# A change to a kernel

A Trainium2 kernel in raw Bass. Each change is traced through the code before it is run; then its result is given, and at the end why.

## The inputs

From the reference program:

~~~python
D_MODEL = 1024
BATCH = 1
SEQ = 256
DEPTH = 2
HGRN_HEADS = 8
HGRN_EXPAND = 128
HGRN_VDIM = 128
HGRN_KEY_WIDTH = HGRN_HEADS * HGRN_EXPAND
HGRN_VAL_WIDTH = HGRN_HEADS * HGRN_VDIM
HGRN_SCALE = HGRN_EXPAND ** -0.5
CHUNK = 64
F_MIN = 1e-6
CONV_CH = D_MODEL
CONV_K = 3
D_FF = 2816
N_EXPERTS = 8
TOP_K = 2
EPS = 1e-6
N_DENSE = (DEPTH + 1) // 2
N_MOE = DEPTH // 2
IN_SPLITS = (HGRN_KEY_WIDTH, HGRN_KEY_WIDTH, HGRN_VAL_WIDTH, HGRN_VAL_WIDTH,
             CONV_CH, CONV_CH, CONV_CH, D_MODEL, D_MODEL)
IN_WIDTH = sum(IN_SPLITS)
DEPTH_2 = 4
N_MIXERS = 3
N_HYENA = (DEPTH_2 + 2) // 3
N_ATTN = (DEPTH_2 + 1) // 3
N_POOL = DEPTH_2 // 3
HY_ORDER = 2
HY_SHORT = 3
HY_EMB = 33
HY_BANDS = (HY_EMB - 1) // 2
HY_FW = 64
HY_INNER = 2
HY_TARGET = 1e-2
HY_FAST_PCT = 0.3
HY_SLOW_PCT = 1.5
HY_MIN_DECAY = math.log(HY_TARGET) / HY_SLOW_PCT
HY_MAX_DECAY = math.log(HY_TARGET) / HY_FAST_PCT
HEAD_DIM = 64
N_HEADS = D_MODEL // HEAD_DIM
N_KV = N_HEADS // 4
WINDOW = 128
def setup_inputs(seed=0):
    out = dict(first_inputs(seed))
    for name, value in second_inputs(seed + 1).items():
        if name != "x":
            out[name + "_2"] = value
    return out
def setup_inputs(seed=0):
    import zlib
    import numpy as np
    out = dict(_drawn_inputs(seed))
    spreads = {}
    factors = {'lower_bounds': 3.55,
     'norm_mix_2': 2.992,
     'hy_b_in_2': 4.079,
     'hy_conv_b_2': 3.91,
     'hy_f_b1_2': 3.917,
     'hy_f_freq_2': 8.0,
     'at_q_gain_2': 8.0,
     'at_k_gain_2': 8.0,
     'at_sink_2': 8.0,
     'pl_b_2': 3.997,
     'pl_scale_2': 38.231,
     'norm_ffn_2': 4.029,
     'hy_b_out_2': 4.496,
     'rel_table_2': 3.459}
    for name, (base, spread) in spreads.items():
        noise = np.random.default_rng([zlib.crc32(name.encode()), seed]).standard_normal(out[name].shape)
        drawn = base * np.exp(spread * noise) if base else spread * noise
        out[name] = jnp.asarray(drawn.astype(out[name].dtype))
    for name, factor in factors.items():
        out[name] = (out[name] * factor).astype(out[name].dtype)
    return out
~~~

## The kernel

This version passes the check below. Parts that the changes do not touch are left out, as marked.

~~~python
import math
from contextlib import ExitStack, nullcontext
import numpy as np
import concourse.bass as bass
from concourse import mybir
F32 = mybir.dt.float32
F32R = mybir.dt.float32r
I32 = mybir.dt.int32
U8 = mybir.dt.uint8
ALU = mybir.AluOpType
ACT = mybir.ActivationFunctionType
AX = mybir.AxisListType
D = 1024
L = 256
T8 = 8
# ... lines 16 to 21 left out
BUF = 2048
# ... lines 23 to 33 left out
    at, out = 0, {}
# ... lines 35 to 40 left out
SEMAPHORES = (
    "mm",
    "act",
# ... lines 44 to 50 stand in the diff
class Book:
    def __init__(self, sem):
        self.sem, self.when, self.bank_of, self.before = sem, {}, {}, {}
        self.restart(True)
    def restart(self, counting=False):
        self.counting = counting
        self.count = dict.fromkeys(self.sem, 0)
        self.turn, self.held, self.owner = 0, set(), [None] * 8
        self.panels = dict.fromkeys(("pe", "act", "dve"), 0)
        self.fed = dict.fromkeys(("act", "dve"), 0)
    def up(self, name, *event):
        self.count[name] += 1
        if event:
            self.when[event] = (self.sem[name], self.count[name])
        return self.sem[name], 1
    def land(self, name, *event):
        self.count[name] += 16
        if event:
            self.when[event] = (self.sem[name], self.count[name])
        return self.sem[name], 16
    def note(self, name, *event):
        self.when[event] = (self.sem[name], self.count[name])
    def at(self, *event):
        assert event in self.when or self.counting, event
        return self.when.get(event) or (None, 0)
    def own(self, name):
        return self.sem[name], self.count[name]
# ... lines 78 to 82 left out
        self.before[group], self.owner[b] = self.owner[b], group
# ... lines 84 to 87 left out
class Blank:
# ... lines 89 to 91 left out
    reciprocal = memset = dma_start = wait_ge = copy_predicated = tensor_reduce = tensor_tensor_scan = op
# ... lines 93 to 97 left out
class Memory:
# ... lines 99 to 102 left out
        self.HX = sb("HX", [128, 2, T8, L], F32R)
        self.HXP = nc.alloc_sbuf_tensor_at("HXP", [128, 2 * BUF], F32, offset=nc.sbuf_base - 8 * BUF)
# ... lines 105 to 108 left out
        self.ident = sb("ident", [128, 128])
        self.ones = sb("ones", [128, 128])
# ... lines 111 to 114 left out
        self.small = sb("small", [128, 256])
        self.qkg = sb("qkg", [128, 2])
        self.hsb = sb("hsb", [128, L])
# ... lines 118 to 128 left out
        self.rs = sb("rs", [128, L])
# ... lines 130 to 134 left out
    def buf(self, i, n=1):
        return self.work[:, i * BUF:(i + n) * BUF]
    def buf8(self, i):
        return self.buf(i).rearrange("p (t n) -> p t n", t=T8)
# ... lines 139 to 158 left out
        for part in (1, 0, 2, 4, 6, 5, 7, 3, 8):
# ... lines 160 to 176 left out
    for part in (4, 0, 5, 1, 2, 3):
# ... lines 178 to 186 left out
def sp_panels(e, k, m, panels, i0, i1):
    for i in range(i0, i1):
# ... lines 189 to 191 left out
        for off, kt, n, src in panels[i]:
            dst = m.raw[:, r, off:off + kt * n].rearrange("p (k n) -> p k n", k=kt)
# ... lines 194 to 233 left out
def pe_take(e, k, m, *group):
    b = k.bank(*group)
    if k.before[group]:
        e.wait_ge(*k.at("free", *k.before[group]))
    return m.psum[b]
# ... lines 239 to 242 left out
def ps(k, m, *group):
    return m.psum[k.bank_of.get(group, 0)]
# ... lines 245 to 255 left out
def pe_gemm(e, k, m, s, name, x, cols, fresh=None, after=None):
    for j in cols:
        i = pe_panel(e, k, m)
        w = weights(m, i, 8, 256)
        o = pe_take(e, k, m, "g", s, name, j)
        pe_weights_still(e, k, o[:, 0:L], w, 0, x, 0, 8, 0, fresh=fresh)
        fresh = None
        pe_weights_still(e, k, o[:, L:2 * L], w, 128, x, 0, 8, 0).then_inc(*k.up("mm", "g", s, name, j))
        k.note("mm", "used", i)
        if after:
            after(j)
# ... lines 267 to 283 left out
    e.activation(rstd, rstd, ACT.Exp, scale=-0.5).then_inc(*k.up("act", "rstd", s))
# ... lines 285 to 304 left out
def dve_scale(e, k, m, s, c, h, rstd, gain):
    e.wait_ge(*k.at("rstd", s))
    e.wait_ge(*k.at("x", s, c))
    e.scalar_tensor_tensor(h[:, c, :], m.X[:, c, :], gain(c), rstd, ALU.mult, ALU.mult).then_inc(*k.up("dve", "h", s, c))
def low_part(e, k, m, s, c, h, engine):
    e.wait_ge(*k.at("hh", s, c))
    hi = m.HX[:, 0, c, :].bitcast(F32)
    e.tensor_tensor(m.HX[:, 1, c, :], h[:, c, :], hi, ALU.subtract).then_inc(*k.up(engine, "hx", s, c))
# ... lines 313 to 321 left out
def act_ahead(e, k, m, s, c0, n, nxt):
    if nxt:
        dst, gain = nxt
# ... lines 325 to 328 left out
def dve_ahead(e, k, m, s, c0, n, nxt):
    if nxt:
        dst, gain = nxt
# ... lines 332 to 371 left out
        half = slice(64 * h, 64 * h + 64)
# ... lines 373 to 379 left out
    for half in range(2):
# ... lines 381 to 393 left out
def dve_begin(e, k, m, panels):
    lo = m.par[:, COLS["lower_bounds"]:COLS["lower_bounds"] + 16]
    l0, l1 = lo[:, 0:8], lo[:, 8:16]
# ... lines 397 to 402 left out
    for half in range(2):
# ... lines 404 to 434 left out
        mm = pe_weights_still(e, k, o[:, L:2 * L], halves[h], 128, m.HX, 0, 4, 4 * h, first=h == 0, final=h == 1)
# ... lines 436 to 461 left out
    for i, (name, half) in enumerate(STEPS):
# ... lines 463 to 523 left out
def act_hgrn(e, k, m, panels, s, last, l, nxt):
# ... lines 525 to 567 left out
    for i, (name, half) in enumerate(STEPS):
# ... lines 569 to 636 left out
    for j in range(4):
        act_panel(e, k, m, panels)
        if l == 1:
            dst, x, gain = routed_rows(m, 2 * j)
# ... lines 641 to 643 left out
def dve_hgrn(e, k, m, panels, s, last, l, nxt):
# ... lines 645 to 679 left out
    for i, (name, half) in enumerate(STEPS):
# ... lines 681 to 695 left out
        if i <= 7:
            for q4 in range(4):
# ... lines 698 to 700 left out
                dst = m.buf(7)[:, q4 * 512:(q4 + 1) * 512].rearrange("p (a n) -> p a n", a=4)
                mk = m.masks[:, i, :].unsqueeze(1).to_broadcast([128, 4, 128])
                src = ps(k, m, "sc", s, i, q4)[:, :].rearrange("p (a n) -> p a n", a=4)
# ... lines 704 to 732 left out
    for j in range(4):
        ga, gb = m.buf(10)[:, j * 512:j * 512 + 512], m.buf(1)[:, j * 512:j * 512 + 512]
# ... lines 735 to 743 left out
def dve_out(e, k, m, panels, s, nxt):
    for j in range(4):
        dve_panel(e, k, m, panels)
        dve_add_x(e, k, m, s, "out", j)
        if s == "hgrn1":
            dst, x, gain = routed_rows(m, 2 * j + 1)
# ... lines 750 to 754 left out
def dve_conv(e, k, m, s, l, cs):
    vp = conv_rows(m)
    for c in cs:
        o, cc = m.buf8(5)[:, c, :], m.buf8(6)[:, c, :]
# ... lines 759 to 774 left out
    n, lo, up, (pv, gv, qv, kv) = level_views(m, i)
# ... lines 776 to 809 left out
def pe_ffn(e, k, m, s, last, after=None):
# ... lines 811 to 835 left out
def act_ffn(e, k, m, panels, s, last, nxt, after=None, sums=True):
# ... lines 837 to 850 left out
        for part in range(3):
# ... lines 852 to 860 left out
def dve_ffn(e, k, m, panels, s, last, nxt, after=None):
# ... lines 862 to 878 left out
        for part in range(3):
# ... lines 880 to 891 left out
def pool_features(e, k, m, a, s):
    zt, fwt, fwi, hx, u, n, bias4 = feature_views(m)
# ... lines 894 to 897 left out
    for f in range(2):
        rows = slice(64 * f, 64 * f + 64)
# ... lines 900 to 902 left out
        src = ((a["hy_f_b1_2"][f], 0), (a["hy_f_bi_2"][f, 0], 1), (a["hy_f_bi_2"][f, 1], 2), (a["hy_f_freq_2"][f], 3))
# ... lines 904 to 906 left out
def pe_feature(e, k, m, st):
    zt, fwt, fwi, hx, u, n, bias4 = feature_views(m)
# ... lines 909 to 916 left out
def dve_feature(e, k, m, st):
    zt, fwt, fwi, hx, u, n, bias4 = feature_views(m)
# ... lines 919 to 934 left out
def act_feature(e, k, m, st):
    zt, fwt, fwi, hx, u, n, bias4 = feature_views(m)
# ... lines 937 to 957 left out
def pe_moe(e, k, m, s, last):
# ... lines 959 to 979 left out
    ms, upper = v["masks"], v["upper"]
# ... lines 981 to 988 left out
    for x in range(8):
# ... lines 990 to 1006 left out
        for j in range(11):
# ... lines 1008 to 1011 left out
            for c in range(2):
                for kk in range(2):
                    t = 2 * j + kk
                    cs = slice(c * 512, c * 512 + 512)
# ... lines 1016 to 1028 left out
def pe_expert_block(e, k, m, o, G, i, j, *event):
    n, kt = (512, 4) if j < 5 else (256, 8)
    xs = slice(i * 128, i * 128 + 128)
    for half in range(8 // kt):
# ... lines 1033 to 1040 left out
        if last:
            mm.then_inc(*k.up("mm", *event))
# ... lines 1043 to 1054 left out
def pe_gather(e, k, m, v, s, p):
    for t in range(8):
        o = pe_take(e, k, m, "ga", s, p, t)
        if t == 0:
            e.wait_ge(*k.at("places", s, p))
            e.wait_ge(*k.at("tx", s))
        for part in range(2):
# ... lines 1062 to 1064 left out
        i.then_inc(*k.up("mm", "ga", s, p, t))
# ... lines 1066 to 1071 left out
def pe_scatter(e, k, m, v, s, p):
    e.wait_ge(*k.at("free", "sgt", s, p))
    for c2 in range(4):
        e.wait_ge(*k.at("y", s, 2 * p + 1, c2 // 2))
        o = pe_take(e, k, m, "back", s, p, c2)
        for c in range(2):
            ch = 2 * c2 + c
# ... lines 1079 to 1082 left out
def act_router_in(e, k, m, a):
    w = a["router_w"][0].rearrange("(k p) e -> p k e", p=128)
    e.dma_start(moe_views(m)["rw"], w).then_inc(*k.land("misc_in", "router"))
def act_moe(e, k, m, a, panels, s, last):
    v = moe_views(m)
    e.wait_ge(*k.at("x", last, 0))
    e.dma_start(v["iota"], a["c_iota"][0, :].partition_broadcast(128)).then_inc(*k.land("misc_in"))
    e.dma_start(v["upper"], a["c_upper"]).then_inc(*k.land("misc_in", "moe consts"))
    e.activation(m.small[:, 192:193], m.epst[:, 0:1], ACT.Ln).then_inc(*k.up("act"))
# ... lines 1092 to 1094 left out
    for c4 in range(2):
        for j in range(2):
            e.wait_ge(*k.at("ht", s, j, c4))
            hi = v["TX"][0][:, j, c4 * 512:c4 * 512 + 512]
            e.activation(hi, ps(k, m, "ht", s, j, c4)[:, :], ACT.Copy, scale=m.rst[:, j:j + 1]).then_inc(*k.up("act", "txh", s, j, c4))
    e.wait_ge(*k.at("ex", s))
    e.activation(v["ex"], v["ex"], ACT.Exp).then_inc(*k.up("act", "exp", s))
    flag = crowded_flag(e, k, m)
    act_gather(e, k, m, v, s, 0)
# ... lines 1104 to 1110 stand in the diff
                if half == (1 if j < 5 else 0):
                    n = hidden_width(j)
# ... lines 1113 to 1115 left out
                    elif x:
# ... lines 1117 to 1122 left out
                act_gather(e, k, m, v, s, p + 1)
        for j in range(11):
# ... lines 1125 to 1130 stand in the diff
            e.wait_ge(*k.at("ey", s, x, c))
            e.activation(v["Y"][:, i, c * 512:c * 512 + 512], ps(k, m, "ey", s, x, c)[:, :], ACT.Copy).then_inc(
# ... lines 1133 to 1135 left out
def act_turn_hidden(e, k, m, s, x, j):
# ... lines 1137 to 1140 left out
    src = ps(k, m, "tr", s, x, j)[:, 0:n].rearrange("p (a n) -> p a n", n=128)
    act_high(e, k, m, m.HT[0][:, 4 * j:4 * j + n // 128, :], src, "hidh", s, x, j)
def act_gather(e, k, m, v, s, p):
    G = m.GT[p % 2]
    for t in range(8):
        e.wait_ge(*k.at("ga", s, p, t))
        if p >= 2 and t == 0:
            e.wait_ge(*k.at("gt free", s, p - 2))
        e.activation(G[:, t, :, :], ps(k, m, "ga", s, p, t)[:, :].rearrange("p (a n) -> p a n", a=2), ACT.Copy).then_inc(
# ... lines 1150 to 1154 left out
    e.activation(v["SGT"][p % 2], ps(k, m, "sgt", s, p)[:, :].rearrange("p (e n) -> p e n", e=2), ACT.Copy).then_inc(
        *k.up("act", "free", "sgt", s, p))
def dve_moe(e, k, m, panels, s, last):
    v = moe_views(m)
    e.wait_ge(*k.at("route", last))
    e.tensor_copy(v["across"], ps(k, m, "route", last)[0:8, 0:L]).then_inc(*k.up("dve", "free", "route", last))
# ... lines 1161 to 1179 left out
    e.tensor_tensor(v["lg"], v["lg"], v["tmp"], ALU.add).then_inc(*k.up("dve"))
    first_max(v["m2"], v["oh2"])
    e.wait_ge(*k.own("dve"))
    e.tensor_tensor(v["msk"], v["oh1"], v["oh2"], ALU.add).then_inc(*k.up("dve", "msk", s))
    e.tensor_tensor(v["ex"], v["m2"], v["m1"], ALU.subtract).then_inc(*k.up("dve"))
    e.wait_ge(*k.at("msk", s))
    e.tensor_scalar(v["rk"], v["msk"], -1000.0, 1000.0, ALU.mult, ALU.add).then_inc(*k.up("dve"))
    for c4 in range(2):
        for j in range(2):
            e.wait_ge(*k.at("txh", s, j, c4))
            cs = slice(c4 * 512, c4 * 512 + 512)
            hi = v["TX"][0][:, j, cs].bitcast(F32)
            e.scalar_tensor_tensor(v["TX"][1][:, j, cs], ps(k, m, "ht", s, j, c4)[:, :], m.rst[:, j:j + 1], hi, ALU.mult, ALU.subtract).then_inc(
# ... lines 1193 to 1197 left out
    e.tensor_tensor(v["rk"], v["rk"], o[:, 0:16].rearrange("p (j e) -> p j e", j=2), ALU.add).then_inc(*k.up("dve", "free", "rank", s))
# ... lines 1199 to 1251 left out
def dve_turn_hidden(e, k, m, s, x, j):
    e.wait_ge(*k.at("hidh", s, x, j))
    n = hidden_width(j)
    src = ps(k, m, "tr", s, x, j)[:, 0:n].rearrange("p (a n) -> p a n", n=128)
# ... lines 1256 to 1297 left out
def sp_crowded(e, k, m, a):
    for x in range(8):
        panels = a["c_experts"][x]
        for j in range(11):
            for half in range(2):
# ... lines 1303 to 1305 left out
                if j < 10:
                    for k4 in range(2):
                        src = panels[4 * (j // 2) + 2 * half + k4].rearrange("p (k n) -> p k n", k=4)
# ... lines 1309 to 1313 left out
        for j in range(4):
            for n, (k0, k1) in enumerate(((0, 8), (8, 16), (16, 22))):
# ... lines 1316 to 1321 left out
                for k2 in range(k0 // 2, k1 // 2):
                    src = panels[22 + k2].rearrange("p (k n) -> p k n", k=2)
                    e.dma_start(crowded_weights(m, 0, k1 - k0)[:, 2 * k2 - k0:2 * k2 - k0 + 2, :],
                                src[:, :, 256 * j:256 * j + 256]).then_inc(*k.land("o_w1", "o y in", x, j, n))
def pe_crowded(e, k, m):
    gb, hid, so, part = crowded_views(m)
# ... lines 1328 to 1365 left out
def act_crowded(e, k, m):
    gb, hid, so, part = crowded_views(m)
    for p in range(4):
        e.wait_ge(*k.at("o gb", p))
        e.activation(gb[:, 2 * p:2 * p + 2, :], m.psum[p][:, :], ACT.Copy).then_inc(*k.up("o_act", "o rows"))
# ... lines 1371 to 1376 left out
def dve_crowded(e, k, m):
    gb, hid, so, part = crowded_views(m)
# ... lines 1379 to 1382 left out
    for x in range(8):
# ... lines 1384 to 1389 left out
        for j in range(4):
            e.wait_ge(*k.at("o y", x, j, 2))
            for c in range(2):
                e.wait_ge(*k.own("o_dve"))
                e.tensor_tensor(part, m.psum[4 + 2 * (j % 2) + c][:, 0:L], gb[:, x, :], ALU.mult).then_inc(*k.up("o_dve"))
                e.wait_ge(*k.own("o_dve"))
                X = m.X[:, 2 * j + c, :]
                e.tensor_tensor(X, X, part, ALU.add).then_inc(*k.up("o_dve", "o x", x, j))
# ... lines 1398 to 1400 left out
def crowded(e, k, m, flag, path, *args):
    with e.If(flag > 0):
        for name in ("mm", "act", "dve", "pool"):
            e.wait_ge(*k.at("places filled", name))
        path(e, k, m, *args)
# ... lines 1406 to 1464 stand in the diff
        e.wait_ge(*k.at("cv", s, 20 + 3 * c))
    else:
        e.wait_ge(*k.at("z", s, 0, 2 * c + 1))
# ... lines 1468 to 1474 stand in the diff
    e.wait_ge(*k.at("free", "zt", s, o_, 1, c))
    for fr in range(2):
        for part in range(2):
            o = pe_take(e, k, m, "zf", s, o_, fr, c, part)
            for j in range(2):
                mm = e.matmul(o[:, :], dft[:, part, j, fr * 128:fr * 128 + 128],
                              m.buf(0)[:, j * 1024 + c * 512:j * 1024 + c * 512 + 512], start=j == 0, stop=j == 1)
            mm.then_inc(*k.up("mm", "zf", s, o_, fr, c, part))
def pe_back(e, k, m, s, o_, c):
    dft = dft_view(m)
    Y = (m.buf(9), m.buf(10))
    e.wait_ge(*k.at("Y part", s, o_, 2 * c + 1, 1))
    for c2 in (2 * c, 2 * c + 1):
        o = pe_take(e, k, m, "zi", s, o_, c2)
        for i in range(2):
            ch = 2 * c2 + i
            for n4 in range(4):
                fr, part = divmod(n4, 2)
                mm = e.matmul(o[:, i * L:(i + 1) * L], Y[part][:, fr * 1024 + ch * 128:fr * 1024 + ch * 128 + 128],
# ... lines 1494 to 1501 stand in the diff
    pe_forward(e, k, m, s, 0, 1)
    pe_back(e, k, m, s, 0, 0)
# ... lines 1504 to 1507 left out
    pe_forward(e, k, m, s, 1, 1)
    pe_back(e, k, m, s, 1, 0)
# ... lines 1510 to 1527 stand in the diff
        if o_ == 0:
            e.wait_ge(*k.at("cv", s, 23))
        else:
            e.wait_ge(*k.at("zf", s, 0, 1, c, 1))
        e.activation(m.buf(0)[:, j * 1024 + c * 512:j * 1024 + c * 512 + 512], ps(k, m, "zt", s, o_, j, c)[:, :],
                     ACT.Copy).then_inc(*k.up("act", "free", "zt", s, o_, j, c))
def act_bias_z(e, k, m, s, f, o_, c):
    z = m.buf8(6)
    e.wait_ge(*k.at("zt", s, o_, 1, c))
    for ch in range(4 * c, 4 * c + 4):
        e.activation(z[:, ch, :], z[:, ch, :], ACT.Copy, scale=m.col("hy_f_bias_2", 16 * f + 8 * o_ + ch)).then_inc(
# ... lines 1539 to 1561 stand in the diff
        e.wait_ge(*k.at("pads", s))
        e.wait_ge(*k.own("act"))
        for i in range(2):
            c = 2 * j + i
            e.activation(m.buf8(4 + c // 8)[:, c % 8, :], pp[c][:, 0:L], ACT.Identity, bias=m.col("hy_conv_b_2", 24 * f + c),
# ... lines 1567 to 1574 left out
    for c in range(8):
        e.wait_ge(*k.at("z", s, 1, c // 2))
        act_high(e, k, m, m.HX[:, 0, c, :], m.buf8(6)[:, c, :], "zh", s, c)
# ... lines 1578 to 1606 stand in the diff
        sl = slice(fr * 1024 + c * 512, fr * 1024 + c * 512 + 512)
        kr, ki = m.buf(KR[o_])[:, sl], m.buf(KI[o_])[:, sl]
        yr, yi, m0, m1 = products(m, n, sl)
        e.wait_ge(*k.at("zf", s, o_, fr, c, 1))
        re, im = (ps(k, m, "zf", s, o_, fr, c, part)[:, :] for part in range(2))
        if n >= 2:
            e.wait_ge(*k.at("Y part", s, o_, n - 2, 1))
        elif o_:
            e.wait_ge(*k.at("Y part", s, 0, n + 2, 1))
# ... lines 1616 to 1619 left out
        e.tensor_tensor(yi, re, ki, ALU.mult).then_inc(*k.up("dve", "free", "zf", s, o_, fr, c, 0))
        e.tensor_tensor(m1, im, kr, ALU.mult).then_inc(*k.up("dve", "free", "zf", s, o_, fr, c, 1))
# ... lines 1622 to 1625 left out
def dve_back(e, k, m, s, o_, c):
    z, gate, rn = m.buf8(6), m.buf8(4 + o_), scale_columns(m, o_)
    for c2 in (2 * c, 2 * c + 1):
        e.wait_ge(*k.at("zi", s, o_, c2))
        o = ps(k, m, "zi", s, o_, c2)
        for i in range(2):
            ch = 2 * c2 + i
            e.wait_ge(*k.at("zb", s, o_, ch))
            e.scalar_tensor_tensor(z[:, ch, :], o[:, i * L:(i + 1) * L], rn[:, ch:ch + 1], z[:, ch, :], ALU.mult, ALU.add).then_inc(
                *k.up("dve"))
        k.note("dve", "free", "zi", s, o_, c2)
# ... lines 1637 to 1652 stand in the diff
            w = [m.col("hy_conv_w_2", (f * 3 + t) * 24 + c) for t in range(3)]
            e.wait_ge(*k.at("tap", s, c))
            e.scalar_tensor_tensor(o, pp[c][:, 1:L + 1], w[1], o, ALU.mult, ALU.add).then_inc(*k.up("dve"))
            e.wait_ge(*k.own("dve"))
            e.scalar_tensor_tensor(o, pp[c][:, 2:L + 2], w[2], o, ALU.mult, ALU.add).then_inc(*k.up("dve", "cv", s, c))
    for o_ in range(2):
# ... lines 1659 to 1666 left out
    for j in range(4):
# ... lines 1668 to 1670 left out
        for i in range(2):
            ch = 2 * j + i
            e.scalar_tensor_tensor(m.X[:, ch, :], o[:, i * L:(i + 1) * L], m.col("hy_b_out_2", 8 * f + ch), m.X[:, ch, :],
                                   ALU.add, ALU.add).then_inc(*k.up("dve", "x", s, ch))
        k.note("dve", "free", "g", s, "out", j)
# ... lines 1676 to 1700 stand in the diff
            yr, yi, m0, m1 = products(m, n, slice(fr * 1024 + c * 512, fr * 1024 + c * 512 + 512))
            e.wait_ge(*k.at("products", s, o_, n, 0))
            e.tensor_tensor(yr, yr, m0, ALU.subtract).then_inc(*k.up("pool"))
            e.wait_ge(*k.at("products", s, o_, n, 1))
            e.tensor_tensor(yi, yi, m1, ALU.add).then_inc(*k.up("pool", "Y part", s, o_, n, 1))
def attn_small(m):
    return [m.small[:, 16 + 32 * i:48 + 32 * i].rearrange("p (j h) -> p j h", j=2) for i in range(4)]
# ... lines 1708 to 1715 left out
def pe_attn(e, k, m, s, last):
# ... lines 1717 to 1732 left out
    def turned(g):
# ... lines 1734 to 1812 left out
def act_attn(e, k, m, a, panels, s, last, nxt):
# ... lines 1814 to 1834 left out
    def exps(g):
        e.wait_ge(*k.at("less", s, g))
        hs = slice(4 * g, 4 * g + 4)
# ... lines 1838 to 1843 left out
    def turned(g):
# ... lines 1845 to 1890 left out
def dve_attn(e, k, m, panels, s, last, nxt):
# ... lines 1892 to 1903 left out
    def softmax(g):
        hs = slice(4 * g, 4 * g + 4)
# ... lines 1906 to 1919 left out
    def turned(g):
        hs = slice(4 * g, 4 * g + 4)
# ... lines 1922 to 1930 left out
    def values(g):
        hs = slice(4 * g, 4 * g + 4)
# ... lines 1933 to 1975 left out
def pe_pooling(e, k, m, s, last):
# ... lines 1977 to 1993 left out
    Z, A = pool_views(m)
    e.wait_ge(*k.at("windows"))
    for g in range(4):
        o = pe_take(e, k, m, "g", s, "out", g)
        e.wait_ge(*k.at("z", s, g))
        for i in range(2):
            ch = 2 * g + i
# ... lines 2001 to 2008 left out
def act_pooling(e, k, m, a, panels, s, last, nxt):
    Z, A = pool_views(m)
# ... lines 2011 to 2029 left out
def dve_pooling(e, k, m, panels, s, last, nxt):
    Z, A = pool_views(m)
# ... lines 2032 to 2041 left out
    for g in range(4):
# ... lines 2043 to 2046 left out
        e.tensor_scalar(y[:, c, :], ps(k, m, "g", s, "out", g)[:, L:2 * L], m.col("pl_b_2", c), m.col("pl_scale_2", c),
                        ALU.add, ALU.mult).then_inc(*k.up("dve", "free", "g", s, "out", g))
        e.wait_ge(*k.own("dve"))
        t = slice(2 * g, 2 * g + 2)
        e.tensor_tensor(m.X[:, t, :], m.X[:, t, :], y[:, t, :], ALU.add).then_inc(*k.up("dve", "x", s, 2 * g + 1))
# ... lines 2052 to 2059 left out
def dve_final(e, k, m, s, last):
    for c in range(T8):
        e.wait_ge(*k.at("rstd", last))
        e.wait_ge(*k.at("sq", last, c))
        e.scalar_tensor_tensor(m.X[:, c, :], m.X[:, c, :], m.col("final_norm", c), m.rs[:, :], ALU.mult, ALU.mult).then_inc(
            *k.up("dve", "x", s, c))
def sp_end(e, k, m, out, last):
    for c0, c1 in ((0, 4), (4, 6), (6, 7), (7, 8)):
        for c in range(c0, c1):
            e.wait_ge(*k.at("x", last, c))
        e.dma_start(out[:, c0:c1, :], m.X[:, c0:c1, :]).then_inc(*k.land("out_done", "out"))
# ... lines 2071 to 2083 left out
def pool_program(e, k, m, a):
# ... lines 2085 to 2089 left out
    pool_ffn(e, k, m, "ffn0")
    pool_sums(e, k, m, "ffn0")
    pool_hgrn(e, k, m, "hgrn1")
# ... lines 2093 to 2102 stand in the diff
    pool_sums(e, k, m, "ffn1")
    pool_sums(e, k, m, "attn")
# ... lines 2105 to 2112 stand in the diff
    pool_ffn(e, k, m, "ffn4")
def before_ffn(m, name, i):
    return m.HXB, lambda c: m.col(name, 8 * i + c)
def before_mixer(m, name, i):
    return m.HX, lambda c: m.col(name, 8 * i + c)
def act_program(e, k, m, a, panels):
    act_begin(e, k, m, a, panels)
    act_hgrn(e, k, m, panels, "hgrn0", "x", 0, before_ffn(m, "norm_ffn", 0))
    def features(j):
        if j in FEATURE_TURNS:
# ... lines 2123 to 2128 stand in the diff
    act_hgrn(e, k, m, panels, "hgrn1", "ffn0", 1, None)
    flag = act_moe(e, k, m, a, panels, "moe", "hgrn1")
    k.note("act", "places filled", "act")
    crowded(e, k, m, flag, act_crowded)
    k.note("o_act", "o end", "o_act")
# ... lines 2134 to 2139 stand in the diff
    act_attn(e, k, m, a, panels, "attn", "ffn1", before_ffn(m, "norm_ffn_2", 1))
    act_ffn(e, k, m, panels, "ffn2", "attn", before_mixer(m, "norm_mix_2", 2))
    act_windows_in(e, k, m, a, "ffn2")
    act_pooling(e, k, m, a, panels, "pool", "ffn2", before_ffn(m, "norm_ffn_2", 2))
    act_ffn(e, k, m, panels, "ffn3", "pool", None, after=loads)
    e.wait_ge(*k.at("x", "ffn3", 0))
    act_dft_load(e, k, m, a, "hy1")
    act_hyena(e, k, m, a, panels, "hy1", "ffn3", 1, before_ffn(m, "norm_ffn_2", 3))
    act_ffn(e, k, m, panels, "ffn4", "hy1", None, sums=False)
def dve_program(e, k, m, panels):
# ... lines 2150 to 2156 left out
    flag = dve_moe(e, k, m, panels, "moe", "hgrn1")
    for c in range(T8):
        k.note("dve", "x", "moe", c)
# ... lines 2160 to 2176 stand in the diff
    pe_hgrn(e, k, m, "hgrn0", "x", 0)
    def features(j):
# ... lines 2179 to 2181 left out
    pe_hgrn(e, k, m, "hgrn1", "ffn0", 1)
    flag = pe_moe(e, k, m, "moe", "hgrn1")
# ... lines 2184 to 2197 stand in the diff
    pe_ffn(e, k, m, "ffn2", "attn")
    pe_pooling(e, k, m, "pool", "ffn2")
    pe_ffn(e, k, m, "ffn3", "pool")
    pe_filters(e, k, m, "hy1", 1, 0)
    pe_last_sums(e, k, m, "ffn3", False)
    pe_filters(e, k, m, "hy1", 1, 1)
    pe_hyena(e, k, m, "hy1", "ffn3")
    pe_ffn(e, k, m, "ffn4", "hy1")
# ... lines 2206 to 2240 left out
def laid_out(inputs):
# ... lines 2242 to 2244 left out
    rows = np.zeros((512, 128), np.float32)
# ... lines 2246 to 2251 left out
def constants():
# ... lines 2253 to 2259 left out
    c["c_upper"] = np.triu(np.ones((128, 128), f), 1)
    c["c_iota"] = np.where(np.arange(128) < CAP, np.arange(128), -5).astype(f).reshape(1, 128)
    s, t = np.arange(128)[:, None], np.arange(128)[None, :]
    masks = np.zeros((128, 8, 128), np.uint8)
    masks[:, 0] = s == t
    for i, n in enumerate(LEVELS):
        masks[:, i + 1] = (s // (2 * n) == t // (2 * n)) & (s % (2 * n) < n) & (t % (2 * n) >= n)
    c["c_masks"] = masks
# ... lines 2268 to 2280 stand in the diff
    c["c_z"] = np.ascontiguousarray(z.T)
    t, u = np.arange(L)[None, :], np.arange(L)[:, None]
    windows = np.zeros((L, 4, L), f)
    for i, w in enumerate((2, 4, 8, 16)):
        lo, hi = np.clip(t - w // 2, 0, L), np.clip(t + w // 2 + 1, 0, L)
        windows[:, i] = np.where((u >= lo) & (u < hi), 1.0 / (hi - lo), 0.0) - (u == t)
    c["c_windows"] = np.ascontiguousarray(windows.reshape(2, 128, 1024).transpose(1, 0, 2).reshape(128, 2048))
    return c
_OUT = (128, T8, L)
def expert_panels(w1, w3, w2):
    out = np.empty((8, 33, 128, BUF), np.float32)
    for half, w in enumerate((w1, w3)):
# ... lines 2293 to 2316 left out
~~~

## The check

Each version is built for the chip and then run in the instruction-level simulator with its race detector on. The run must end, and the outputs must be finite and agree with the reference within bounds. A version can fail by a data race, a semaphore race, a deadlock, NaN or inf, wrong values, a read of memory that it has not written, or a refusal by the build. The simulator fills memory that was never written with NaN and refuses most reads of bytes that still belong to an earlier tile.

## Change 1, to the kernel above

~~~diff
--- before.py
+++ after.py
@@ -44,7 +44,7 @@
     "dve",
     "pool",
     "raw0", "raw1", "raw2", "raw3", "raw4", "raw5",
-    "x0_in", "x1_in", "ident_in", "vectors_in", "consts_in", "misc_in", "bias_in", "sink_in", "feat_in", "hy_in",
+    "x0_in", "x1_in", "ident_in", "vectors_in", "consts_in", "misc_in", "bias_in", "sink_in", "feat_in", "across_in", "hy_in",
     "out_done",
     "o_mm", "o_act", "o_dve", "o_w1", "o_w3",
 )
@@ -1104,7 +1104,8 @@
     for x in range(8):
         p, i = divmod(x, 2)
         if x == 6:
-            act_hyena_loads(e, k, m, a, 0, ("ga", s, 3, 7), ("gt free", s, 2))
+            e.wait_ge(*k.at("ga", s, 3, 7))
+            act_features_across(e, k, m, 0)
         for j in range(6):
             for half in range(4 if j < 5 else 2):
                 act_panel(e, k, m, panels)
@@ -1125,6 +1126,9 @@
             act_panel(e, k, m, panels)
             if j == 0:
                 act_turn_hidden(e, k, m, s, x, 5)
+        if x == 7:
+            e.wait_ge(*k.at("gt free", s, 2))
+            act_hyena_loads(e, k, m, a, 0)
         if i == 0 and p > 0:
             e.wait_ge(*k.at("back", s, p - 1, 3))
         for c in range(2):
@@ -1406,59 +1410,60 @@
         e.wait_ge(*k.at("o end", "o_mm"))
         e.wait_ge(*k.at("o end", "o_act"))
         e.wait_ge(*k.at("o end", "o_dve"))
-FW, BW, EVEN, ODD, KR, KI = (1, 9), (2, 10), (6, 11), (5, 4), (7, 2), (8, 1)
+EVEN, ODD, KR, KI = (7, 10), (9, 11), (1, 7), (2, 8)
 DECAY = (4, 8)
+PADS = 6
+PIECES = [(part, c) for part in range(2) for c in range(2)]
+FILTER_TURNS = {0: ("spec", 0, 3), 2: ("l1", 0), 3: ("spec", 1, 0), 4: ("spec", 1, 1), 5: ("spec", 1, 2), 6: ("spec", 1, 3), 9: ("l1", 1)}
 def pads(m):
-    out = []
-    for c in range(24):
-        rows = m.buf((0, 9, 10, 11)[c // 7])[:, 0:7 * (L + 2)].rearrange("p (t n) -> p t n", t=7)
-        out.append(rows[:, c % 7, :])
-    return out
+    rows = m.buf(0)[:, 0:PADS * (L + 2)].rearrange("p (t n) -> p t n", t=PADS)
+    return [rows[:, c % PADS, :] for c in range(24)]
 def dft_view(m):
     return m.buf(3).rearrange("p (m k n) -> p m k n", m=4, k=2)
 def filter_rows(m, f):
-    half = slice(64 * f, 64 * f + 64)
-    return m.hsb[half, :], m.small[half, :], m.HXP[half, :]
+    if f:
+        return m.hsb[:, :], m.small[:, :], m.buf(6)
+    return m.HXP[:, BUF:BUF + L], m.HXP[:, BUF + L:BUF + 2 * L], m.HXP[:, 0:BUF]
+def filter_halves(f):
+    return slice(64 * f, 64 * f + 64), slice(64 - 64 * f, 128 - 64 * f)
 def scale_columns(m, o_):
     return m.lbt[:, 36 + 8 * o_:44 + 8 * o_]
-def act_hyena_loads(e, k, m, a, f, *free):
-    for event in free:
-        e.wait_ge(*k.at(*event))
-    e.dma_start(filter_rows(m, f)[2], a["hy_f_w3_2"][f]).then_inc(*k.land("hy_in"))
+def act_hyena_loads(e, k, m, a, f):
+    w = filter_rows(m, f)[2]
+    for d, half in enumerate(filter_halves(f)):
+        e.dma_start(w[half, :], a["hy_f_w3_2"][f][:, d * BUF:d * BUF + BUF]).then_inc(*k.land("hy_in"))
     e.dma_start(m.buf(DECAY[f]).rearrange("p (j n) -> p j n", j=2), a["c_decay"]).then_inc(*k.land("hy_in", "hy_in", f))
+def act_features_across(e, k, m, f):
+    own, other = filter_halves(f)
+    e.dma_start(filter_rows(m, f)[0][other, :], m.hsb[own, :]).then_inc(*k.land("across_in", "across", f))
 def act_dft_load(e, k, m, a, s):
     e.dma_start(dft_view(m), a["c_dft"]).then_inc(*k.land("misc_in", "dft", s))
 def pe_filters(e, k, m, s, f, o_):
-    hs, hb, fw3 = filter_rows(m, f)
+    w = filter_rows(m, f)[2]
     e.wait_ge(*k.at("hy_in", f))
-    e.wait_ge(*k.at("sin", 2))
-    for d, x in ((0, hs), (1, hb)):
-        if d:
-            e.wait_ge(*k.at("backward", s))
+    e.wait_ge(*k.at("backward", s))
+    for d in range(2):
         for j in range(2):
             for c in range(2):
                 o = pe_take(e, k, m, "fil", s, o_, d, j, c)
-                cc = d * 2048 + o_ * 1024 + c * 512
-                e.matmul(o[:, :], x[:, j * 128:j * 128 + 128], fw3[:, cc:cc + 512], start=True, stop=True).then_inc(
+                cc = o_ * 1024 + c * 512
+                e.matmul(o[:, :], filter_rows(m, f)[d][:, j:L:2], w[:, cc:cc + 512], start=True, stop=True).then_inc(
                     *k.up("mm", "fil", s, o_, d, j, c))
-def pe_spectra(e, k, m, s, last):
-    dft = dft_view(m)
+def pe_spectrum(e, k, m, s, o_, n):
+    part, c = PIECES[n]
+    dft, src = dft_view(m), m.buf((ODD if part else EVEN)[o_])
     e.wait_ge(*k.at("dft", s))
-    for o_ in range(2):
-        for part, src in ((0, m.buf(EVEN[o_])), (1, m.buf(ODD[o_]))):
-            for c in range(2):
-                e.wait_ge(*k.at("odd" if part else "even", s, o_, c))
-                for fr in range(2):
-                    o = pe_take(e, k, m, "spec", s, o_, part, fr, c)
-                    for j in range(2):
-                        mm = e.matmul(o[:, :], dft[:, part, j, fr * 128:fr * 128 + 128],
-                                      src[:, j * 1024 + c * 512:j * 1024 + c * 512 + 512], start=j == 0, stop=j == 1)
-                    mm.then_inc(*k.up("mm", "spec", s, o_, part, fr, c))
-        o = pe_take(e, k, m, "l1", s, o_)
-        e.wait_ge(*k.at("abs", s, o_))
-        for ch in range(8):
-            mm = e.matmul(o[:, ch:ch + 1], m.buf(FW[o_])[:, ch * 128:ch * 128 + 128], m.ones[:, 0:1], start=True, stop=True)
-        mm.then_inc(*k.up("mm", "l1", s, o_))
+    e.wait_ge(*k.at("filtered", s, o_, part, 1, c))
+    for j in range(2):
+        o = pe_take(e, k, m, "spec", s, o_, part, c, j)
+        e.matmul(o[:, :], dft[:, part, j, 0:128], src[:, j * 1024 + c * 512:j * 1024 + c * 512 + 512],
+                 start=True, stop=True).then_inc(*k.up("mm", "spec", s, o_, part, c, j))
+def pe_l1(e, k, m, s, o_):
+    o = pe_take(e, k, m, "l1", s, o_)
+    e.wait_ge(*k.at("abs", s, o_))
+    for ch in range(8):
+        mm = e.matmul(o[:, ch:ch + 1], m.buf(EVEN[o_])[:, ch * 128:ch * 128 + 128], m.ones[:, 0:1], start=True, stop=True)
+    mm.then_inc(*k.up("mm", "l1", s, o_))
 def pe_turn_z(e, k, m, s, o_, c):
     z = m.buf8(6)
     if o_ == 0:
@@ -1468,7 +1473,7 @@
     for j in range(2):
         o = pe_take(e, k, m, "zt", s, o_, j, c)
         for i in range(4):
-            mm = e.transpose(o[:, i * 128:i * 128 + 128], z[:, 4 * c + i, j * 128:j * 128 + 128], m.ident[:, :])
+            mm = e.transpose(o[:, i * 128:i * 128 + 128], z[:, 4 * c + i, j:L:2], m.ident[:, :])
         mm.then_inc(*k.up("mm", "zt", s, o_, j, c))
 def pe_forward(e, k, m, s, o_, c):
     dft = dft_view(m)
@@ -1494,8 +1499,15 @@
                               dft[:, 2 + part, fr, :], start=n4 == 0, stop=n4 == 3)
         mm.then_inc(*k.up("mm", "zi", s, o_, c2))
 def pe_hyena(e, k, m, s, last):
-    pe_spectra(e, k, m, s, last)
-    pe_gemm(e, k, m, s, "in", m.HX, range(12), fresh=("hx", last))
+    for n in range(3):
+        pe_spectrum(e, k, m, s, 0, n)
+    for j in range(12):
+        pe_gemm(e, k, m, s, "in", m.HX, [j], fresh=None if j else ("hx", last))
+        turn = FILTER_TURNS.get(j, ("",))
+        if turn[0] == "spec":
+            pe_spectrum(e, k, m, s, turn[1], turn[2])
+        elif turn[0] == "l1":
+            pe_l1(e, k, m, s, turn[1])
     pe_turn_z(e, k, m, s, 0, 0)
     pe_turn_z(e, k, m, s, 0, 1)
     pe_forward(e, k, m, s, 0, 0)
@@ -1510,18 +1522,33 @@
     pe_back(e, k, m, s, 1, 1)
     pe_gemm(e, k, m, s, "out", m.HX, range(4), fresh=("zx", s))
 def act_absolute(e, k, m, s, o_):
-    for b in (FW[o_], BW[o_]):
-        e.wait_ge(*k.at("odd", s, o_, 1))
-        e.activation(m.buf(b), m.buf(b), ACT.Abs).then_inc(*k.up("act", "absolute", s, b))
-def act_spectrum(e, k, m, s, o_, part):
-    dst = m.buf((KI if part else KR)[o_])
+    for b in (EVEN[o_], ODD[o_]):
+        e.wait_ge(*k.at("spec", s, o_, 1, 1, 1))
+        e.activation(m.buf(b), m.buf(b), ACT.Abs).then_inc(*k.up("act", "absolute", s, o_))
+def spectrum_parts(m, o_, part, c):
+    x = m.buf((KI if part else KR)[o_])
+    return x[:, c * 512:c * 512 + 512], x[:, 1024 + c * 512:1536 + c * 512]
+def act_spectrum(e, k, m, s, o_, n):
+    part, c = PIECES[n]
+    lower, upper = spectrum_parts(m, o_, part, c)
     if o_:
         e.wait_ge(*k.at("l1", s, 0))
-    for c in range(2):
-        for fr in range(2):
-            e.wait_ge(*k.at("spec", s, o_, part, fr, c))
-            e.activation(dst[:, fr * 1024 + c * 512:fr * 1024 + c * 512 + 512], ps(k, m, "spec", s, o_, part, fr, c)[:, :], ACT.Copy).then_inc(
-                *k.up("act", "free", "spec", s, o_, part, fr, c))
+    e.wait_ge(*k.at("spec", s, o_, part, c, 1))
+    e.activation(upper, ps(k, m, "spec", s, o_, part, c, 1)[:, :], ACT.Copy).then_inc(*k.up("act", "free", "spec", s, o_, part, c, 1))
+def dve_spectrum_parts(e, k, m, s, o_, n):
+    part, c = PIECES[n]
+    lower, upper = spectrum_parts(m, o_, part, c)
+    if o_:
+        e.wait_ge(*k.at("l1", s, 0))
+    e.wait_ge(*k.at("spec", s, o_, part, c, 0))
+    e.wait_ge(*k.at("free", "spec", s, o_, part, c, 1))
+    o = ps(k, m, "spec", s, o_, part, c, 0)[:, :]
+    e.tensor_tensor(lower, o, upper, ALU.add).then_inc(*k.up("dve"))
+    e.wait_ge(*k.own("dve"))
+    if part:
+        e.tensor_tensor(upper, upper, o, ALU.subtract).then_inc(*k.up("dve", "free", "spec", s, o_, part, c, 0))
+    else:
+        e.tensor_tensor(upper, o, upper, ALU.subtract).then_inc(*k.up("dve", "free", "spec", s, o_, part, c, 0))
 def act_turn_z(e, k, m, s, f, o_, c):
     for j in range(2):
         e.wait_ge(*k.at("zt", s, o_, j, c))
@@ -1539,23 +1566,28 @@
             *k.up("act", "zb", s, o_, ch))
 def act_hyena(e, k, m, a, panels, s, last, f, nxt):
     act_rstd(e, k, m, last, m.rs[:, :])
-    act_absolute(e, k, m, s, 0)
-    act_spectrum(e, k, m, s, 0, 0)
-    act_absolute(e, k, m, s, 1)
-    act_spectrum(e, k, m, s, 0, 1)
+    if f == 0:
+        e.wait_ge(*k.at("fil", s, 1, 1, 1, 1))
     for c in range(T8):
         e.wait_ge(*k.at("h", last, c))
         e.activation(m.HX[:, 0, c, :], m.buf8(0)[:, c, :], ACT.Copy).then_inc(*k.up("act", "hh", last, c))
-    act_spectrum(e, k, m, s, 1, 0)
-    act_spectrum(e, k, m, s, 1, 1)
+    for n in range(3):
+        act_spectrum(e, k, m, s, 0, n)
     pp = pads(m)
-    e.wait_ge(*k.at("l1", s, 1))
+    e.wait_ge(*k.at("hx", last, 7))
     for j in range(12):
         act_panel(e, k, m, panels)
+        turn = FILTER_TURNS.get(j - 1, ("",))
+        if turn[0] == "spec":
+            act_spectrum(e, k, m, s, turn[1], turn[2])
+            if turn[2] == 3:
+                act_absolute(e, k, m, s, turn[1])
         e.wait_ge(*k.at("g", s, "in", j))
         o = ps(k, m, "g", s, "in", j)
         for i in range(2):
             c = 2 * j + i
+            if c >= PADS:
+                e.wait_ge(*k.at("cv", s, c - PADS))
             e.activation(pp[c][:, 1:L + 1], o[:, i * L:(i + 1) * L], ACT.Identity, bias=m.col("hy_b_in_2", 24 * f + c)).then_inc(
                 *k.up("act", "pp", s, c))
         k.note("act", "free", "g", s, "in", j)
@@ -1578,29 +1610,27 @@
     for j in range(4):
         act_panel(e, k, m, panels)
         act_ahead(e, k, m, s, 2 * j, 2, nxt)
-def dve_filters(e, k, m, s, f, o_):
+def dve_filter(e, k, m, s, last, f, o_, n):
+    d, j, c = n // 4, n // 2 % 2, n % 2
     dec = m.buf(DECAY[f]).rearrange("p (j n) -> p j n", j=2)
-    for d, b in ((0, FW[o_]), (1, BW[o_])):
-        for j in range(2):
-            for c in range(2):
-                e.wait_ge(*k.at("fil", s, o_, d, j, c))
-                e.tensor_tensor(m.buf(b)[:, j * 1024 + c * 512:j * 1024 + c * 512 + 512], ps(k, m, "fil", s, o_, d, j, c)[:, :],
-                                dec[:, j, c * 512:c * 512 + 512], ALU.mult).then_inc(*k.up("dve", "free", "fil", s, o_, d, j, c))
-def dve_halves(e, k, m, s, last, o_):
-    fw, bw, even, odd = (m.buf(b[o_]).rearrange("p (j n) -> p j n", j=2) for b in (FW, BW, EVEN, ODD))
-    e.wait_ge(*k.own("dve"))
-    if o_:
+    dst = m.buf((ODD if d else EVEN)[o_])
+    if d and o_:
         e.wait_ge(*k.at("sums", last))
-    for dst, op, name in ((even, ALU.add, "even"), (odd, ALU.subtract, "odd")):
-        for c in range(2):
-            cs = slice(512 * c, 512 * c + 512)
-            e.tensor_tensor(dst[:, :, cs], fw[:, :, cs], bw[:, :, cs], op).then_inc(*k.up("dve", name, s, o_, c))
-def dve_norm_alone(e, k, m, s, h, rstd, gain):
-    for c in range(T8 + 1):
-        if c < T8:
-            dve_scale(e, k, m, s, c, h, rstd, gain)
-        if c:
-            low_part(e, k, m, s, c - 1, h, "dve")
+    e.wait_ge(*k.at("fil", s, o_, d, j, c))
+    e.tensor_tensor(dst[:, j * 1024 + c * 512:j * 1024 + c * 512 + 512], ps(k, m, "fil", s, o_, d, j, c)[:, :],
+                    dec[:, j, c * 512:c * 512 + 512], ALU.mult).then_inc(*k.up("dve", "free", "fil", s, o_, d, j, c))
+    k.note("dve", "filtered", s, o_, d, j, c)
+def dve_absolute(e, k, m, s, o_):
+    x = m.buf(EVEN[o_])
+    e.wait_ge(*k.at("absolute", s, o_))
+    e.tensor_tensor(x, x, m.buf(ODD[o_]), ALU.max).then_inc(*k.up("dve"))
+    e.wait_ge(*k.own("dve"))
+    e.tensor_tensor(x[:, 0:1024], x[:, 0:1024], x[:, 1024:2048], ALU.add).then_inc(*k.up("dve", "abs", s, o_))
+def dve_norm_alone(e, k, m, s, c, h, rstd, gain):
+    if c < T8:
+        dve_scale(e, k, m, s, c, h, rstd, gain)
+    if c:
+        low_part(e, k, m, s, c - 1, h, "dve")
 def dve_spectrum(e, k, m, s, o_, c):
     for fr in range(2):
         n = 2 * c + fr
@@ -1637,16 +1667,32 @@
         e.wait_ge(*k.own("dve"))
         zz = z[:, 2 * c2:2 * c2 + 2, :]
         e.tensor_tensor(zz, zz, gate[:, 2 * c2:2 * c2 + 2, :], ALU.mult).then_inc(*k.up("dve", "z", s, o_, c2))
+def dve_factors_l1(e, k, m, s, o_):
+    e.wait_ge(*k.at("l1", s, o_))
+    e.reciprocal(scale_columns(m, o_), ps(k, m, "l1", s, o_)[:, 0:8]).then_inc(*k.up("dve", "free", "l1", s, o_))
 def dve_hyena(e, k, m, panels, s, last, f, gain, nxt):
-    dve_halves(e, k, m, s, last, 0)
-    dve_halves(e, k, m, s, last, 1)
-    dve_norm_alone(e, k, m, last, m.buf8(0), m.rs[:, :], gain)
-    for o_ in range(2):
-        e.wait_ge(*k.at("l1", s, o_))
-        e.reciprocal(scale_columns(m, o_), ps(k, m, "l1", s, o_)[:, 0:8]).then_inc(*k.up("dve", "free", "l1", s, o_))
+    for n in range(3):
+        dve_filter(e, k, m, s, last, f, 1, n)
+    if f == 0:
+        for n in range(3, 8):
+            dve_filter(e, k, m, s, last, f, 1, n)
+    for c in range(T8 + 1):
+        dve_norm_alone(e, k, m, last, c, m.buf8(0), m.rs[:, :], gain)
+        if f and c < 5:
+            dve_filter(e, k, m, s, last, f, 1, 3 + c)
+    for n in range(3):
+        dve_spectrum_parts(e, k, m, s, 0, n)
     pp = pads(m)
     for j in range(12):
         dve_panel(e, k, m, panels)
+        turn = FILTER_TURNS.get(j - 1, ("",))
+        if turn[0] == "spec":
+            dve_spectrum_parts(e, k, m, s, turn[1], turn[2])
+        elif turn[0] == "l1":
+            dve_factors_l1(e, k, m, s, turn[1])
+        turn = FILTER_TURNS.get(j - 2, ("",))
+        if turn[0] == "spec" and turn[2] == 3:
+            dve_absolute(e, k, m, s, turn[1])
         for i in range(2):
             c = 2 * j + i
             o = m.buf8(4 + c // 8)[:, c % 8, :]
@@ -1676,25 +1722,27 @@
         if j:
             dve_ahead(e, k, m, s, 2 * j - 2, 2, nxt)
     dve_ahead(e, k, m, s, 6, 2, nxt)
-def pool_backward(e, k, m, s):
+def pool_backward(e, k, m, s, f):
+    plus, minus, w = filter_rows(m, f)
+    own, other = filter_halves(f)
     e.wait_ge(*k.at("sin", 2))
-    e.tensor_copy(m.small[:, :], m.hsb[:, :]).then_inc(*k.up("pool"))
     e.wait_ge(*k.own("pool"))
-    e.memset(m.small[:, 0:1], 0.0).then_inc(*k.up("pool", "backward", s))
+    if f == 0:
+        e.wait_ge(*k.at("ga", "moe", 3, 7))
+        e.tensor_copy(plus[own, :], m.hsb[own, :]).then_inc(*k.up("pool"))
+        e.wait_ge(*k.own("pool"))
+    e.tensor_copy(minus[own, :], m.hsb[own, :]).then_inc(*k.up("pool"))
+    e.wait_ge(*k.at("across", f))
+    e.wait_ge(*k.own("pool"))
+    e.memset(plus[other, 0:1], 0.0).then_inc(*k.up("pool"))
+    e.wait_ge(*k.own("pool"))
+    e.tensor_scalar(minus[other, :], plus[other, :], -1.0, None, ALU.mult).then_inc(*k.up("pool", "backward", s))
 def pool_hyena(e, k, m, s, last):
-    for o_ in range(2):
-        A, B = m.buf(FW[o_]), m.buf(BW[o_])
-        e.wait_ge(*k.at("absolute", s, BW[o_]))
-        e.tensor_tensor(A[:, 0:1024], A[:, 0:1024], A[:, 1024:2048], ALU.add).then_inc(*k.up("pool"))
-        e.tensor_tensor(B[:, 0:1024], B[:, 0:1024], B[:, 1024:2048], ALU.add).then_inc(*k.up("pool"))
-        e.wait_ge(*k.own("pool"))
-        e.tensor_tensor(A[:, 0:1024], A[:, 0:1024], B[:, 0:1024], ALU.add).then_inc(*k.up("pool", "abs", s, o_))
-    e.wait_ge(*k.at("l1", s, 1))
+    rows = m.buf(0)[:, 0:PADS * (L + 2)].rearrange("p (t n) -> p t n", t=PADS)
     e.wait_ge(*k.at("hx", last, 7))
-    for b in (0, 9, 10, 11):
-        rows = m.buf(b)[:, 0:7 * (L + 2)].rearrange("p (t n) -> p t n", t=7)
-        e.memset(rows[:, :, 0:1], 0.0).then_inc(*k.up("pool"))
-        e.memset(rows[:, :, L + 1:L + 2], 0.0).then_inc(*k.up("pool", "pads", s))
+    e.wait_ge(*k.own("pool"))
+    e.memset(rows[:, :, 0:1], 0.0).then_inc(*k.up("pool"))
+    e.memset(rows[:, :, L + 1:L + 2], 0.0).then_inc(*k.up("pool", "pads", s))
     for o_ in range(2):
         for n in range(4):
             c, fr = divmod(n, 2)
@@ -2093,10 +2141,10 @@
     pool_numbers(e, k, m, "moe", "hgrn1")
     pool_sums(e, k, m, "hgrn1", False)
     pool_rows(e, k, m, "moe", "hgrn1")
+    pool_backward(e, k, m, "hy0", 0)
     k.note("pool", "places filled", "pool")
     flag = crowded_flag(e, k, m)
     crowded(e, k, m, flag, lambda *args: None)
-    pool_backward(e, k, m, "hy0")
     pool_hyena(e, k, m, "hy0", "final")
     pool_sums(e, k, m, "hy0")
     pool_ffn(e, k, m, "ffn1")
@@ -2105,8 +2153,8 @@
     pool_ffn(e, k, m, "ffn2")
     pool_sums(e, k, m, "ffn2")
     pool_sums(e, k, m, "pool")
-    pool_backward(e, k, m, "hy1")
     pool_ffn(e, k, m, "ffn3")
+    pool_backward(e, k, m, "hy1", 1)
     pool_sums(e, k, m, "ffn3", False)
     pool_hyena(e, k, m, "hy1", "ffn3")
     pool_sums(e, k, m, "hy1")
@@ -2123,6 +2171,9 @@
             act_feature(e, k, m, FEATURE_TURNS[j])
     def loads(j):
         if j == 2:
+            e.wait_ge(*k.at("backward", "hy0"))
+            act_features_across(e, k, m, 1)
+        elif j == 10:
             act_hyena_loads(e, k, m, a, 1)
     act_ffn(e, k, m, panels, "ffn0", "hgrn0", before_mixer(m, "norm_mix", 1), after=features)
     act_router_in(e, k, m, a)
@@ -2134,6 +2185,7 @@
     act_dft_load(e, k, m, a, "hy0")
     for c in range(4):
         act_square(e, k, m, "moe", 2 * c, 2)
+    e.wait_ge(*k.at("backward", "hy0"))
     act_final(e, k, m, "final", "moe")
     act_hyena(e, k, m, a, panels, "hy0", "final", 0, before_ffn(m, "norm_ffn_2", 0))
     act_ffn(e, k, m, panels, "ffn1", "hy0", before_mixer(m, "norm_mix_2", 1))
@@ -2160,17 +2212,19 @@
     k.note("dve", "places filled", "dve")
     crowded(e, k, m, flag, dve_crowded)
     k.note("o_dve", "o end", "o_dve")
-    dve_filters(e, k, m, "hy0", 0, 0)
+    for n in range(4):
+        dve_filter(e, k, m, "hy0", "final", 0, 0, n)
     dve_final(e, k, m, "final", "moe")
-    dve_filters(e, k, m, "hy0", 0, 1)
+    for n in range(4, 8):
+        dve_filter(e, k, m, "hy0", "final", 0, 0, n)
     dve_hyena(e, k, m, panels, "hy0", "final", 0, lambda c: m.col("norm_mix_2", c), before_ffn(m, "norm_ffn_2", 0))
     dve_ffn(e, k, m, panels, "ffn1", "hy0", before_mixer(m, "norm_mix_2", 1))
     dve_attn(e, k, m, panels, "attn", "ffn1", before_ffn(m, "norm_ffn_2", 1))
     dve_ffn(e, k, m, panels, "ffn2", "attn", before_mixer(m, "norm_mix_2", 2))
     dve_pooling(e, k, m, panels, "pool", "ffn2", before_ffn(m, "norm_ffn_2", 2))
     dve_ffn(e, k, m, panels, "ffn3", "pool", None)
-    dve_filters(e, k, m, "hy1", 1, 0)
-    dve_filters(e, k, m, "hy1", 1, 1)
+    for n in range(8):
+        dve_filter(e, k, m, "hy1", "ffn3", 1, 0, n)
     dve_hyena(e, k, m, panels, "hy1", "ffn3", 1, lambda c: m.col("norm_mix_2", 24 + c), before_ffn(m, "norm_ffn_2", 3))
     dve_ffn(e, k, m, panels, "ffn4", "hy1", None)
 def pe_program(e, k, m):
@@ -2184,14 +2238,14 @@
     k.note("mm", "places filled", "mm")
     crowded(e, k, m, flag, pe_crowded)
     k.note("o_mm", "o end", "o_mm")
-    pe_filters(e, k, m, "hy0", 0, 0)
     pe_hold(e, k, m, "sum", "moe")
     pe_sums(e, k, m, "moe", 0, 8)
     k.release("sum", "moe")
-    pe_filters(e, k, m, "hy0", 0, 1)
+    pe_filters(e, k, m, "hy0", 0, 0)
     pe_hold(e, k, m, "sum", "final")
     pe_sums(e, k, m, "final", 0, 8)
     k.release("sum", "final")
+    pe_filters(e, k, m, "hy0", 0, 1)
     pe_hyena(e, k, m, "hy0", "final")
     pe_ffn(e, k, m, "ffn1", "hy0")
     pe_attn(e, k, m, "attn", "ffn1")
@@ -2268,13 +2322,15 @@
     n, k = np.arange(256)[:, None], np.arange(256)[None, :]
     ph = ((2 * k + 1) * n) % 1024 * (2 * np.pi / 1024)
     fc, fs = np.cos(ph), -np.sin(ph)
-    m = np.stack([fc, fs, fc.T / 256, fs.T / 256])
+    places = np.concatenate([np.arange(0, 256, 2), np.arange(1, 256, 2)])
+    turned = np.concatenate([np.arange(128), np.arange(255, 127, -1)])
+    m = np.stack([fc[places][:, turned], fs[places][:, turned], fc.T[turned] / 256, fs.T[turned] / 256])
     c["c_dft"] = np.ascontiguousarray(m.reshape(4, 2, 128, 256).transpose(2, 0, 1, 3).astype(f))
     pos = np.linspace(0.0, 1.0, L, dtype=f)[:, None]
     lo, hi = math.log(1e-2) / 1.5, math.log(1e-2) / 0.3
     deltas = np.abs(np.linspace(lo, hi, D, dtype=f))
     dec = np.exp(-pos * deltas[None, :]).astype(f)
-    c["c_decay"] = np.ascontiguousarray(dec.reshape(2, 128, D).transpose(1, 0, 2))
+    c["c_decay"] = np.ascontiguousarray(dec[places].reshape(2, 128, D).transpose(1, 0, 2))
     fr = np.linspace(1e-4, 15, 16, dtype=f)[None, :]
     ang = (f(2.0 * math.pi / L) * np.arange(L, dtype=f)[:, None]) * fr
     z = np.concatenate([pos, np.cos(ang), -np.sin(ang)], axis=1).astype(f)
~~~

### Trace

1. Hunks in order.
 - A semaphore `across_in` is added.
 - In `act_moe`, the across copy goes at `x == 6` and the weight and decay loads at `x == 7`.
 - Bufs become `EVEN, ODD, KR, KI = (7, 10), (9, 11), (1, 7), (2, 8)`. Pads shrink to six rows in buf 0, and filter weights span 128 partitions (HXP for f=0, buf 6 for f=1).
 - `pe_filters`, `pe_spectrum` and `pe_l1` are rewritten. Time is split even/odd with step 2, and `FILTER_TURNS` interleaves the pieces with the twelve input gemms.
 - ACT and DVE get split spectra and max-based absolutes. Pool gets a new `pool_backward` and loses the abs sums.
 - Program orders and the tables `c_dft` and `c_decay` change.

2. Filter algebra. For f=0 `own` is 0:64 and `other` 64:128. `plus` holds the features in both halves with column 0 of `other` zeroed; `minus` has `other` negated. Weights put columns 0:2048 in `own` and 2048:4096 in `other`. One K=128 matmul then gives fw+bw for d=0 and fw-bw for d=1, the old even and odd. For f=1 the halves swap, and `filter_halves(1)` swaps the loads alike.

3. Time order. `[:, j:L:2]` gives even steps for j=0 and odd for j=1. `places` orders the `c_dft` rows and `c_decay` the same way, and z is transposed with `j:L:2`. Inverse columns stay in natural time, so `zi` comes out in natural order.

4. Are the folded spectra right? Row k of the upper half is frequency 255-k, with phase pi*n - theta. The cosine becomes (-1)^n cos theta, so upper = E - O; code: `tensor_tensor(upper, o, upper, subtract)` with o=E, upper=O. For -sin the upper is O - E; code: `upper, upper, o`. Lower is E + O in both. `turned` lists 0..127 then 255..128, matching forward columns and inverse rows. Values agree.

5. The L1 norm. |a|+|b| = max(|a+b|, |a-b|), which is ACT Abs on both bufs, DVE `ALU.max`, then the time halves added. `pe_l1` sums columns 0:1024 of `EVEN[o_]`. Correct.

6. HXP lies at `sbuf_base - 8 * BUF`, 16,384 bytes back; HX is 2*8*256*4 = 16,384 bytes, so HXP appears to be HX. Does writing `hh` destroy f=0 weights? `act_hyena` waits `("fil", s, 1, 1, 1, 1)`, the last f=0 filter matmul, before the hi writes, and `low_part` waits `hh`. That closes it. For f=1 the operands are hsb, small and buf 6, so no wait is needed there.

7. f=0 loads. The old load of all HXP columns waited for both `("ga", s, 3, 7)` and `("gt free", s, 2)`. Now features in the second half wait for the first event alone, and weights in the first half for the second after the ACT queue passed the first. Where GT[0] lies stands in left-out lines.

8. Pool chain. `pool_backward` waits `sin`, `ga`, copies `own` rows, waits `across`, zeroes one column, waits on itself, then negates. The self-wait before the negation matters because the negation reads the column that the memset wrote. The DMA writes only `other`, Pool only `own` before the wait. For f=1 the copy into hsb 0:64 waits `("backward", "hy0")`, whose Pool instructions had read those rows and waited for across 0. Start partitions are 0 and 64; no PSUM operand on Pool.

9. DMA semaphores. `across_in` reaches 16 then 32; the second copy follows `backward`, after Pool passed 16. `hy_in` gets three DMAs per filter, 48 then 96; PE waits for full totals, so the warning about partial completions does not bite. The f=1 DMAs start long after PE passed 48.

10. f=1 loads at j == 10 of `ffn3` into buf 6 and buf 8, without a wait of their own. Buf 8 was loaded at j == 2 already. Buf 6 is new that early; its users in pooling or the ffn stand in left-out lines, so this stays unresolved. Likewise buf 7 written by `dve_filter` after ffn3: the `fil` matmul is issued after `pe_ffn`, so PE and DVE users are past. Bufs 9 and 10 were written there before. Buf 11 waits `("sums", last)`.

11. Buffer reuse in hyena. KR[1]=7 is EVEN[0]: both spectrum helpers wait `("l1", s, 0)` when `o_`, after PE's last read. KI[1]=8 is the f=1 decay: the last filter precedes `dve_absolute(0)` on DVE and hence l1. Y bufs 9 and 10 come after `dve_factors_l1(1)`. Conv outputs in buf 4 follow `pads`, which follows `hx` 7, after all filters.

12. Pad ring. ACT at c>=6 waits `("cv", s, c - PADS)`: at j=3 it needs c=0,1 (DVE trip 0); at j=11 it needs 16,17 (trip 8). Edges are zeroed once and ACT writes only 1..L. The first ACT write waits `hx` 7, the last reader of h in buf 0. `zt` overwrites buf 0 after cv 23 for the ACT copies shown.

13. Cycles? PE takes run s0a s0b s1a s1b s2a s2b g0 s3a, then s3b reuses s0a, freed by DVE before its loop. l1(0), after g2, needs `abs`: ACT absolutes at j=1, DVE at j=2 ahead of its conv work. Spec(1,0) follows g3; ACT takes it at j=4. g6 reuses the bank of spec(1,0) part 0, freed by DVE trip 4, needing only g4. l1(1) after g9 needs DVE trip 8; its bank is freed by trip 6. No cycle appears.

14. Prologues. hy0: DVE n=0..3 needs PE filters 0, after sums of moe; `dve_final` needs rstd moe from ACT, whose extra `backward` wait depends only on Pool. hy1: filters 0, last sums, filters 1; DVE interleaves n=3..7 with the norm, whose rstd follows the sums PE already issued. These proceed.

15. PSUM. In `dve_spectrum_parts` each op has one PSUM input and one SBUF input, as the Trainium skill demands for VectorE. The bank of part 0 is freed only by the second op, the other by ACT.

16. Weighing. The arithmetic, events and bank rotation close. What remains open are hidden aliases: the split of HXP in step 7 and buf 6 at j == 10. The riskiest new access is the early write of HXP's second half, which the wait on `("ga", s, 3, 7)` closes as far as printed. The forecast is a pass, with a data race as the main alternative.

Verdict before the run: it passes the check (chance of passing: 73 in 100).

### Result

The version passed the check. It also gave the right result on a Trainium2 chip.

## Why change 1 passed

A near version deadlocked:

~~~text
DeadlockException: Deadlock detected!
simulate(): machine quiescent with 6 timeline(s) still parked — deadlock:
  Core 0: ACT waits for DVE, DVE waits for PL, PL waits for ACT.
  The program has branches, so an instruction said to be still to come may never run.
  Core 0: ACT is stuck at I-6013 (Activation, kernel.py:359): s_dve (Sem102) is 1500 and must be >= 1501. DVE I-10628 (TensorTensor, kernel.py:871) would add 1, but comes 1 instruction after I-10627, where DVE is stuck; 341 more instructions would add to it.
[cut]
~~~

From that version to this one:

~~~diff
--- before.py
+++ after.py
@@ -2154,6 +2154,6 @@
     pool_sums(e, k, m, "ffn2")
     pool_sums(e, k, m, "pool")
+    pool_ffn(e, k, m, "ffn3")
     pool_backward(e, k, m, "hy1", 1)
-    pool_ffn(e, k, m, "ffn3")
     pool_sums(e, k, m, "ffn3", False)
     pool_hyena(e, k, m, "hy1", "ffn3")
~~~

Filter 1's features cross partitions by an ACT DMA issued inside `ffn3`: `loads(2)` runs `act_features_across(e, k, m, 1)`. `pool_backward(..., "hy1", 1)` waits for it with `e.wait_ge(*k.at("across", f))`. Pool also has work of its own in that layer, `pool_ffn(e, k, m, "ffn3")`. Each engine runs its program in order, so the place most likely to break is the order of these two Pool calls. The version moves `pool_backward` behind `pool_ffn`; the kernel before the change had it ahead, but there it waited for no `across` event.

The near version differs only in that order. Pool stops in `pool_backward` before any of its `ffn3` work. The message gives the ring: "ACT waits for DVE, DVE waits for PL, PL waits for ACT". ACT is stuck at an Activation needing `s_dve` 1501 while it stands at 1500; DVE I-10628 would add 1, but DVE is stuck one instruction earlier, at I-10627. Likely that one waits for a Pool result of `ffn3`, and ACT has not reached the copy; the part of the message shown names neither Pool's event nor DVE's, and the bodies of the ffn functions are left out.

The rule comes from the code and the message: a wait may not stand ahead of work on the same engine that its signaller needs. This version also ran right on a chip.

The trace in hindsight. The pass was reached without testing the order that mattered: step 8 follows Pool inside `pool_backward`, and steps 13 and 14 never place that call against `pool_ffn` of `ffn3`.

Step 14 is false: "extra `backward` wait depends only on Pool". For f=0 that event also needs ACT's `across` DMA and PE's `("ga", "moe", 3, 7)`.

Step 13 is false: "needing only g4". DVE's spectrum call in trip 4 precedes that trip's conv work; it follows trip 3 and waits for `("l1", s, 0)` and the spectrum events.

Steps 7 and 10 rested on left-out lines (`GT[0]`, users of buf 6). The pass finds no fault there in the run made, without showing the layout.

To carry over. When a Pool step comes to wait for a DMA that ACT issues inside a layer, check that Pool's own work in that layer, on which ACT depends through DVE, is queued before the wait.
